# A change to a kernel

A Trainium2 kernel in Tile for eight cores. Each change is traced through the code before it is run; then its result is given, and at the end why.

## The reference

~~~python
import jax, jax.numpy as jnp
from jax import lax
import numpy as np
D_MODEL = 1024
BATCH = 1
SEQ = 512
DEPTH = 1
GRID_W = 64
N_HEADS = 16
HEAD_DIM = D_MODEL // N_HEADS
ATTN_WIDTH = N_HEADS * HEAD_DIM
WIN_ROWS = 8
WIN_COLS = 16
Q_COLS = 16
K_COLS = 32
N_CBLK = GRID_W // Q_COLS
LRU_WIDTH = D_MODEL
LRU_BLOCKS = 16
LRU_BLOCK = LRU_WIDTH // LRU_BLOCKS
LRU_C = 8.0
CONV_W = 4
CONV_LEFT = 2
D_FF = 2816
FFN_RES = 0.5
EPS = 1e-6
IN_WIDTH = 2 * LRU_WIDTH + 3 * ATTN_WIDTH + 2 * D_MODEL
kernel_name = 'hybrid_rglru_natten_macaron_block'
def _rmsnorm(x, g):
    xf = x.astype(jnp.float32)
    y = xf * lax.rsqrt(jnp.mean(xf * xf, axis=-1, keepdims=True) + EPS)
    return (y * g.astype(jnp.float32)).astype(x.dtype)
def _swiglu(h, w_gu, w_down):
    g, u = jnp.split(h @ w_gu, 2, axis=-1)
    return (jax.nn.silu(g) * u) @ w_down
def _centred_dwconv(x, w, b):
    S = x.shape[1]
    xp = jnp.pad(x, ((0, 0), (CONV_LEFT, CONV_W - 1 - CONV_LEFT), (0, 0)))
    y = b
    for k in range(CONV_W):
        y = y + xp[:, k:k + S] * w[k]
    return y
def _lin_combine(left, right):
    a1, b1 = left
    a2, b2 = right
    return a1 * a2, a2 * b1 + b2
def _rglru_scan(xc, w_gates, b_gates, lam):
    B_, S, W = xc.shape
    xb = xc.reshape(B_, S, LRU_BLOCKS, LRU_BLOCK)
    gates = jnp.einsum('bsni,gnio->gbsno', xb, w_gates.astype(jnp.float32)).reshape(2, B_, S, W)
    gates = gates + b_gates.astype(jnp.float32)[:, None, None, :]
    r = jax.nn.sigmoid(gates[0])
    i = jax.nn.sigmoid(gates[1])
    log_a = -LRU_C * r * jax.nn.softplus(-lam.astype(jnp.float32))
    a = jnp.exp(log_a)
    bx = jnp.sqrt(-jnp.expm1(2.0 * log_a)) * (i * xc)
    _, h = lax.associative_scan(_lin_combine, (a, bx), axis=1)
    return h
def _col_tables():
    qc = np.arange(GRID_W).reshape(N_CBLK, Q_COLS)
    kstart = np.clip(np.arange(N_CBLK) * Q_COLS - WIN_COLS // 2, 0, GRID_W - K_COLS)
    kc = kstart[:, None] + np.arange(K_COLS)[None, :]
    cs = np.clip(qc - WIN_COLS // 2, 0, GRID_W - WIN_COLS)
    valid = (kc[:, None, :] >= cs[:, :, None]) & (kc[:, None, :] < cs[:, :, None] + WIN_COLS)
    dc = np.clip(kc[:, None, :] - qc[:, :, None], -(WIN_COLS - 1), WIN_COLS - 1) + WIN_COLS - 1
    return kc, valid, dc
def _neighbourhood_attention(q, k, v, rpb):
    B_, S, H, Dh = q.shape
    rows = S // GRID_W
    kr = min(WIN_ROWS, rows)
    kc, valid, dc = _col_tables()
    kg = k.reshape(B_, rows, GRID_W, H, Dh)[:, :, kc]
    vg = v.reshape(B_, rows, GRID_W, H, Dh)[:, :, kc]
    qg = jnp.moveaxis(q.reshape(B_, rows, N_CBLK, Q_COLS, H, Dh), 1, 0)
    rpb32 = rpb.astype(jnp.float32)
    mask = valid[None, None, :, :, None, :]
    def row_block(args):
        r, q_r = args
        rs = jnp.clip(r - kr // 2, 0, rows - kr)
        k_r = lax.dynamic_slice_in_dim(kg, rs, kr, axis=1)
        v_r = lax.dynamic_slice_in_dim(vg, rs, kr, axis=1)
        s = jnp.einsum('bnqhd,brnkhd->bhnqrk', q_r, k_r, preferred_element_type=jnp.float32)
        dr = rs + jnp.arange(kr) - r + WIN_ROWS - 1
        bias = rpb32[:, dr][:, :, dc]
        s = s + jnp.transpose(bias, (0, 2, 3, 1, 4))[None]
        s = jnp.where(mask, s, -jnp.inf)
        shp = s.shape
        p = jax.nn.softmax(s.reshape(shp[:4] + (kr * K_COLS,)), axis=-1).reshape(shp)
        return jnp.einsum('bhnqrk,brnkhd->bnqhd', p.astype(v.dtype), v_r)
    o = lax.map(row_block, (jnp.arange(rows), qg))
    return jnp.moveaxis(o, 0, 1).reshape(B_, S, H * Dh)
def setup_float32(seed: int = 0) -> dict:
    key = jax.random.key(0)
    ks = jax.random.split(key, 20)
    f32 = jnp.float32
    nrm = lambda k, shape, s: jax.random.normal(k, shape, f32) * s
    u = jax.random.uniform(ks[10], (DEPTH, 2, LRU_WIDTH), f32, minval=0.9, maxval=0.999)
    sg = u ** (1.0 / LRU_C)
    lru_lambda = jnp.log(sg) - jnp.log1p(-sg)
    return {
        'x': jax.random.normal(ks[0], (BATCH, SEQ, D_MODEL), f32),
        'norm_ffn1': 1.0 + nrm(ks[1], (DEPTH, D_MODEL), 0.02),
        'w_ffn1_gu': nrm(ks[2], (DEPTH, D_MODEL, 2 * D_FF), D_MODEL ** -0.5),
        'w_ffn1_down': nrm(ks[3], (DEPTH, D_FF, D_MODEL), D_FF ** -0.5),
        'norm_mix': 1.0 + nrm(ks[4], (DEPTH, D_MODEL), 0.02),
        'w_in': nrm(ks[5], (DEPTH, D_MODEL, IN_WIDTH), D_MODEL ** -0.5),
        'conv_w': nrm(ks[6], (DEPTH, CONV_W, LRU_WIDTH), CONV_W ** -0.5),
        'conv_b': nrm(ks[7], (DEPTH, LRU_WIDTH), 0.01),
        'lru_w_gates': nrm(ks[8], (DEPTH, 2, 2, LRU_BLOCKS, LRU_BLOCK, LRU_BLOCK), LRU_BLOCK ** -0.5),
        'lru_b_gates': nrm(ks[9], (DEPTH, 2, 2, LRU_WIDTH), 0.1),
        'lru_lambda': lru_lambda,
        'q_norm': 1.0 + nrm(ks[11], (DEPTH, HEAD_DIM), 0.02),
        'k_norm': 1.0 + nrm(ks[12], (DEPTH, HEAD_DIM), 0.02),
        'rel_pos_bias': nrm(ks[13], (DEPTH, N_HEADS, 2 * WIN_ROWS - 1, 2 * WIN_COLS - 1), 0.1),
        'w_out': nrm(ks[14], (DEPTH, D_MODEL, D_MODEL), D_MODEL ** -0.5),
        'norm_ffn2': 1.0 + nrm(ks[15], (DEPTH, D_MODEL), 0.02),
        'w_ffn2_gu': nrm(ks[16], (DEPTH, D_MODEL, 2 * D_FF), D_MODEL ** -0.5),
        'w_ffn2_down': nrm(ks[17], (DEPTH, D_FF, D_MODEL), D_FF ** -0.5),
    }
def reference_float32(x, norm_ffn1, w_ffn1_gu, w_ffn1_down, norm_mix, w_in, conv_w, conv_b,
              lru_w_gates, lru_b_gates, lru_lambda, q_norm, k_norm, rel_pos_bias, w_out,
              norm_ffn2, w_ffn2_gu, w_ffn2_down):
    B_, S, _ = x.shape
    splits = list(np.cumsum([LRU_WIDTH, LRU_WIDTH, ATTN_WIDTH, ATTN_WIDTH, ATTN_WIDTH, D_MODEL]))
    for l in range(DEPTH):
        x = x + FFN_RES * _swiglu(_rmsnorm(x, norm_ffn1[l]), w_ffn1_gu[l], w_ffn1_down[l])
        h = _rmsnorm(x, norm_mix[l])
        xr, gr, q, k, v, ga, gb = jnp.split(h @ w_in[l], splits, axis=-1)
        xc = _centred_dwconv(xr, conv_w[l], conv_b[l]).astype(jnp.float32)
        h_fwd = _rglru_scan(xc, lru_w_gates[l, 0], lru_b_gates[l, 0], lru_lambda[l, 0])
        h_bwd = jnp.flip(_rglru_scan(jnp.flip(xc, 1), lru_w_gates[l, 1], lru_b_gates[l, 1],
                                     lru_lambda[l, 1]), 1)
        y_lru = ((h_fwd + h_bwd) * jax.nn.gelu(gr.astype(jnp.float32))).astype(x.dtype)
        q = _rmsnorm(q.reshape(B_, S, N_HEADS, HEAD_DIM), q_norm[l]) * (HEAD_DIM ** -0.5)
        k = _rmsnorm(k.reshape(B_, S, N_HEADS, HEAD_DIM), k_norm[l])
        v = v.reshape(B_, S, N_HEADS, HEAD_DIM)
        y_att = _neighbourhood_attention(q, k, v, rel_pos_bias[l]).astype(x.dtype)
        y = jax.nn.sigmoid(ga) * y_lru + jax.nn.sigmoid(gb) * y_att
        x = x + y @ w_out[l]
        x = x + FFN_RES * _swiglu(_rmsnorm(x, norm_ffn2[l]), w_ffn2_gu[l], w_ffn2_down[l])
    return x
_drawn_inputs = setup_float32
def setup_float32(seed=0):
    import zlib
    import numpy as np
    out = dict(_drawn_inputs(seed))
    spreads = {}
    factors = {'norm_ffn1': 5.866,
     'norm_mix': 6.441,
     'lru_b_gates': 4.611,
     'q_norm': 8.0,
     'k_norm': 8.0,
     'rel_pos_bias': 26.106,
     'norm_ffn2': 24.843,
     'conv_b': 5.657}
    for name, (base, spread) in spreads.items():
        noise = np.random.default_rng([zlib.crc32(name.encode()), seed]).standard_normal(out[name].shape)
        drawn = base * np.exp(spread * noise) if base else spread * noise
        out[name] = __import__('jax').numpy.asarray(drawn.astype(out[name].dtype))
    for name, factor in factors.items():
        out[name] = (out[name] * factor).astype(out[name].dtype)
    return out
def setup_inputs():
    return {k: jnp.asarray(v).astype(jnp.bfloat16) for k, v in setup_float32(0).items()}
def reference(**inputs):
    out = reference_float32(**{k: v.astype(jnp.float32) for k, v in inputs.items()})
    return jax.tree.map(lambda v: v.astype(jnp.bfloat16), out)
~~~

## The kernel

This version passes the check below. Parts that the changes do not touch are left out, as marked.

~~~python
import concourse.bass as bass
import concourse.tile as tile
from concourse import mybir
_AX = ("core_a", "core_b", "hbm")
S = 512
D = 1024
FF = 2816
FFC = FF // 8
NH = 2
W = S // NH
CA = 254
MT = [128, 128, 96]
# ... lines 13 to 16 left out
BF = mybir.dt.bfloat16
# ... lines 18 to 23 left out
SET_RSQ = "abs_reciprocal_sqrt_and_small"
SET_SILU = "silu_and_others"
SET_EXP = "exp_and_others"
SET_LN = "natural_log_exp_and_others"
KS = [0, 8, 24, 32]
KIND = [0, 1, 1, 2]
G_XR, G_GR, G_Q, G_K, G_V, G_GA, G_GB = range(7)
# ... lines 31 to 44 left out
def nat(ap, h):
    return ap.rearrange("p (r h c) -> p h r c", h=NH, c=64 // NH)[:, h]
def rc(ap):
    return ap.rearrange("p (r c) -> p r c", c=64 // NH)
def r64(ap):
    return ap.rearrange("p (r c) -> p r c", c=64)
def kernel(tc: tile.TileContext, ins: dict, outs: list) -> None:
# ... lines 52 to 60 left out
    ):
# ... lines 62 to 66 left out
            return pp.tile([128, 8, 128], BF, name="tp", tag="tp", bufs=2)
# ... lines 68 to 84 left out
        win = [cp.tile([128, 8, 128], BF, name=f"win{g}") for g in range(7)]
# ... lines 86 to 100 left out
        def load_win(g):
            nc.sync.dma_start(out=win[g][:], in_=wiv[:, :, g, bass.ds(pid * 128, 128)])
# ... lines 103 to 105 left out
        idn = ctile([128, 128], BF, "idn")
# ... lines 107 to 111 left out
        tiny = ctile([128, 1], F32, "tiny")
        gmix_b = ctile([128, 1], BF, "gmix_b")
        gff2_b = ctile([128, 1], BF, "gff2_b")
        convb_b = ctile([128, 1], BF, "convb_b")
        convw_b = ctile([128, 4], BF, "convw_b")
        bg_b = ctile([128, 2, 2], BF, "bg_b")
        lam_b = ctile([128, 2], BF, "lam_b")
# ... lines 119 to 124 left out
        convb = ctile([128, 1], F32, "convb")
        convw = ctile([128, 4], F32, "convw")
        qkn = ctile([128, 2], F32, "qkn")
        hbg = ctile([128, 2, 2], F32, "hbg")
        lam = ctile([128, 2], F32, "lam")
        la = ctile([128, 2], F32, "la")
        sp4 = ctile([128, 2], F32, "sp4")
        dg = ctile([128, 4, 128], BF, "dg")
        TB = 265
        tbr = ctile([128, 2, TB], BF, "tbr")
# ... lines 135 to 151 left out
        xTg = ctile([128, S], F32, "xTg")
        act = [[[ctile([MT[t], W], BF, f"act{f}_{h}_{t}") for t in range(3)] for h in range(NH)] for f in range(2)]
        part1 = [ctile([128, 8, W], BF, f"part1_{h}") for h in range(NH)]
        hT = [sp.tile([128, 8, W], BF, name=f"hT{h}") for h in range(NH)]
# ... lines 156 to 159 left out
        rstd1b = sp.tile([128, S], F32, name="rstd1b")
        coll = tc.collective(replica_groups=[list(range(8))], shared_outs=shared, sems=len(shared))
        man = tc.manual_schedule(engines={ET.PE, ET.Activation, ET.SP, ET.Pool, ET.DVE})
        with coll as cc, man:
# ... lines 164 to 171 left out
            def warm(n, cols=128):
                w_ = mm()
                for i in range(n):
                    nc.tensor.matmul(
                        w_[:, 0:cols], lhsT=onesm[:],
                        rhs=onesm[:].unsqueeze(1).broadcast_to([128, cols // 128, 128]), start=True, stop=True,
                    )
            def gu_load(wt, src, k0, k1):
# ... lines 180 to 185 stand in the diff
            load_x(2)
            load_x(3)
# ... lines 188 to 197 stand in the diff
            )
            nc.gpsimd.iota(pi[:], pattern=[[0, 1]], base=0, channel_multiplier=1)
            nc.gpsimd.iota(kki[:], pattern=[[1, 32]], base=0, channel_multiplier=0)
            nc.vector.memset(epsq[:], EPS)
            nc.vector.memset(nln4[:], -LN4)
            nc.vector.memset(tiny[:], 1e-30)
# ... lines 204 to 207 left out
            nc.vector.memset(bd1[:], 0.0)
            nc.vector.memset(bd1[0:64, 0:64], 1.0)
            nc.vector.memset(bd1[64:128, 64:128], 1.0)
            nc.vector.tensor_copy(out=idf[:], in_=idn[:])
# ... lines 212 to 218 stand in the diff
                    compare_op=ALU.is_equal, fill=0.0,
                )
                nc.gpsimd.dma_start(out=convw_b[:], in_=ins["conv_w"][0].rearrange("k p -> p k"))
                nc.gpsimd.dma_start(out=rp_dr[:].rearrange("(h f) -> h f", h=2), in_=rp_sb[:])
                nc.gpsimd.dma_start(out=convb_b[:], in_=pcol(ins["conv_b"][0]))
                nc.gpsimd.dma_start(out=bg_b[:], in_=ins["lru_b_gates"][0].rearrange("d g p -> p d g"))
# ... lines 225 to 233 left out
                nc.gpsimd.dma_start(out=tbr[:], in_=tb_dr[:].rearrange("h p j -> p h j"))
                for j, nm in enumerate(("q_norm", "k_norm")):
                    for n in range(2):
                        nc.sync.dma_start(out=qkn_b[n * 64 : n * 64 + 64, j : j + 1], in_=pcol(ins[nm][0]))
                nc.sync.dma_start(out=gff2_b[:], in_=pcol(ins["norm_ffn2"][0]))
            warm(22)
            gps = mm()
            for k in range(8):
                nc.tensor.matmul(
# ... lines 243 to 248 stand in the diff
                for k in range(8):
                    nc.tensor.transpose(tp[:, k, :], xt[i][:, k * 128 : k * 128 + 128], idn[:])
                sl = slice(j * 128, j * 128 + 128)
                nc.vector.tensor_tensor(
                    out=hT[h][:, 0:split, sl], in0=tp[:, 0:split, :],
                    in1=g1T[:, 0:split].unsqueeze(2).broadcast_to([128, split, 128]), op=ALU.mult,
                )
                for k in range(split, 8):
                    nc.scalar.activation(out=hT[h][:, k, sl], in_=tp[:, k, :], func=AF.Copy, scale=g1T[:, k : k + 1])
            def x_sq(i):
                sqj = sp.tile([128, D], BF, name="sqj", bufs=1)
                nc.scalar.activation(out=sqj[:], in_=xt[i][:], func=AF.Square, accum_out=ms[:, i : i + 1])
            def x_rs(h):
                sl = slice(2 * h, 2 * h + 2)
                nc.scalar.activation(
                    out=rs1[:, sl], in_=ms[:, sl], func=AF.Abs_reciprocal_sqrt, scale=1.0 / D, bias=epsq[:]
                )
            def x_bc(h):
                p_ = mm()
                for j in range(2):
                    i = 2 * h + j
                    nc.tensor.matmul(
                        p_[:, j * 128 : j * 128 + 128], lhsT=rs1[:, i : i + 1].broadcast_to([128, 128]), rhs=idf[:],
                        start=True, stop=True,
                    )
                nc.scalar.copy(out=rstd1b[:, h * W : h * W + W], in_=p_[:, 0:W])
# ... lines 275 to 297 left out
            def mask_consts():
# ... lines 299 to 301 left out
                nc.vector.tensor_scalar(out=lo[:, 0:1], in0=qq[:], scalar1=-8.0, scalar2=0.0, op0=ALU.add, op1=ALU.max)
                nc.vector.tensor_copy(out=lo[:, 1:2], in_=qq[:])
                nc.vector.tensor_scalar(out=lo[:, 2:3], in0=qq[:], scalar1=8.0, scalar2=16.0, op0=ALU.add, op1=ALU.min)
                for j in range(3):
                    nc.vector.tensor_scalar(out=msk[:, j, :], in0=kk[:], scalar1=lo[:, j : j + 1], scalar2=None, op0=ALU.subtract)
                nc.vector.tensor_scalar(out=pen[:], in0=msk[:], scalar1=0.0, scalar2=-1e30, op0=ALU.is_lt, op1=ALU.mult)
                nc.vector.tensor_scalar(out=msk[:], in0=msk[:], scalar1=16.0, scalar2=-1e30, op0=ALU.is_ge, op1=ALU.mult)
                nc.vector.tensor_tensor(out=pen[:], in0=pen[:], in1=msk[:], op=ALU.add)
# ... lines 310 to 322 left out
                    for t in range(3):
                        for u in range(2):
                            gu_mm(P6[t][u], wgu1, hT[0], k, t, u)
            gu0(0, 4)
# ... lines 327 to 337 stand in the diff
                p_ = tpf()
                for j in range(2):
                    i = 2 * h + j
                    nc.tensor.matmul(
                        p_[:, j * 128 : j * 128 + 128], lhsT=rs1[:, i : i + 1].broadcast_to([128, 128]), rhs=idf[:],
                        start=True, stop=True,
                    )
                nc.scalar.copy(out=rstd1b[:, h * W : h * W + W], in_=p_[:, 0:W])
            rb = [rstd1b[:, h * W : h * W + W] for h in range(NH)]
            for t in range(3):
                gu_evac(0, 0, t, *P6[t], rb[0])
            def down1(h, s2s, last):
                for s2 in s2s:
                    p_ = mm()
                    for j in range(2):
                        s = 2 * s2 + j
                        for t in range(3):
                            nc.tensor.matmul(
                                p_[:, j * W : j * W + W], lhsT=wd1[: MT[t], t, s * 128 : s * 128 + 128],
# ... lines 357 to 359 left out
                    if s2 % 2 == 0:
                        nc.scalar.copy(out=dst, in_=p_[:])
                    else:
                        nc.vector.tensor_copy(out=dst, in_=p_[:])
                if last:
                    ag(recv1[h][:], part1[h][:], rearrange="R p S c -> S p R c")
            def sum1(h):
                sl = slice(h * W, h * W + W)
                p_ = mm()
                for r in range(8):
                    nc.tensor.matmul(p_[:, 0:W], lhsT=idn[:], rhs=recv1[h][:, r, :], start=(r == 0), stop=(r == 7))
                nc.vector.scalar_tensor_tensor(
                    out=x1b[h][:], in0=p_[:, 0:W], scalar=gmix[:], in1=xTg[:, sl], op0=ALU.mult, op1=ALU.add
                )
                ag(x1g[h][:], x1b[h][:], repeat="R p c -> S p R c")
                nc.vector.tensor_tensor(out=x1[:, sl], in0=p_[:, 0:W], in1=xT[:, sl], op=ALU.add)
                sq = wp.tile([128, W], BF, name="sq")
                nc.scalar.activation(out=sq[:], in_=x1[:, sl], func=AF.Square)
                return sq
            def ss_col(i, sq):
                pss = tpf()
                for j in range(2):
                    nc.tensor.matmul(
                        pss[:, j : j + 1], lhsT=sq[:, j * 128 : j * 128 + 128], rhs=ones_col[:], start=True, stop=True
                    )
                ss = wp.tile([128, 2], F32, name="ssc_s")
                nc.vector.tensor_copy(out=ss[:], in_=pss[:, 0:2])
                ag(ssc[i][:], ss[:], repeat="R p c -> S p R c")
                return ss
            def rstd_col(i):
                m_ = wp.tile([128, 2], F32, name="msc")
                nc.vector.tensor_reduce(out=m_[:], in_=ssc[i][:].rearrange("p r c -> p c r"), axis=AX.X, op=ALU.add)
                nc.vector.tensor_scalar(out=m_[:], in0=m_[:], scalar1=1.0 / D, scalar2=EPS, op0=ALU.mult, op1=ALU.add)
# ... lines 393 to 399 stand in the diff
                        p_[:, j * 128 : j * 128 + 128], lhsT=q_[:, j : j + 1].broadcast_to([128, 128]), rhs=idf[:],
# ... lines 401 to 407 stand in the diff
                nc.tensor.matmul(pb[:, 0:TB], lhsT=jdn[:], rhs=tbr[:, hh, :], start=True, stop=True)
                if eng is nc.gpsimd:
                    pbs = wp.tile([128, TB], BF, name="pbs", bufs=1)
                    nc.scalar.copy(out=pbs[:], in_=pb[:, 0:TB])
                    pb = pbs
                for j in range(3):
                    o = 16 - 8 * j
                    eng.tensor_tensor(
                        out=biasM[:, j, hh, :].rearrange("p (g r k) -> p r g k", r=8, g=2),
                        in0=bass.AP(tensor=pb[:].tensor, offset=pb[:, o : o + 1].offset, ap=[list(pb[:].ap[0]), [31, 8], [16, 2], [1, 16]]),
# ... lines 418 to 431 stand in the diff
            bias_tab(1, nc.vector)
            tp = tpt()
            for i in range(4):
                nc.tensor.transpose(tp[:, i, :], xt[i][:, bass.ds(pid_pe * 128, 128)], idn[:])
            nc.vector.tensor_copy(out=gmix[:], in_=gmix_b[:])
# ... lines 437 to 458 stand in the diff
            nc.vector.tensor_scalar(
                out=qkn[:, 0:1], in0=qkn_b[:, 0:1], scalar1=0.125, scalar2=None, op0=ALU.mult
            )
# ... lines 462 to 487 stand in the diff
            th = mtile("th", F32, (128, 2, S))
            a_ = mtile("a", F32, (128, 2, S))
            a2 = mtile("a2", F32, (128, 2, S))
# ... lines 491 to 497 stand in the diff
                nc.scalar.activation(out=dst, in_=dst, func=AF.Exp, scale=-0.5)
            def proj(h, g):
                p_ = mm()
                for k in range(8):
                    nc.tensor.matmul(
                        p_[:, 0:W], lhsT=win[g][:, k, :], rhs=x1g[h][:, k, :], start=(k == 0), stop=(k == 7)
                    )
                return p_
            def evac(h, dst, p_, off=0, eng=None):
                (eng or nc.vector).tensor_tensor(
                    out=dst[:, off + h * W : off + h * W + W], in0=p_[:, 0:W], in1=rstd[h][:], op=ALU.mult
                )
            def r64b(ap):
                return ap.rearrange("p (r b c) -> p b r c", b=4, c=16)
            def bb(ap):
                return ap.rearrange("p (b rc) -> p b rc", b=4)
            def blk(t_, h):
                return t_[:].rearrange("p (b rc) -> p b rc", b=4)[:, :, 64 * h : 64 * h + 64]
# ... lines 516 to 520 left out
            def evac_v(h, p_):
                nc.vector.tensor_tensor(
                    out=blk(vE, h).rearrange("p b (r c) -> p b r c", c=16), in0=r64b(p_[:, 0:W]), in1=r64b(rstd[h][:]), op=ALU.mult
                )
                odd(vO, vE, h)
# ... lines 526 to 528 left out
            def qk_sq(h, p_):
                qs = wp.tile([128, W], F32, name="qs", bufs=4)
                nc.vector.tensor_tensor(
                    out=qs[:].rearrange("p (b r c) -> p b r c", b=4, c=16), in0=r64b(p_[:, 0:W]), in1=r64b(rstd[h][:]), op=ALU.mult
                )
                q2 = wp.tile([128, W], BF, name="q2", bufs=4)
                nc.scalar.activation(out=q2[:], in_=qs[:], func=AF.Square)
                return qs, q2
            def qk_bd(pq, which, q2):
                nc.tensor.matmul(pq[:, which * W : which * W + W], lhsT=bd1[:], rhs=q2[:], start=True, stop=True)
            def qk_norm(h, qs, ks, rq):
                for dst, p0, p1 in ((qz[0], 0, 64), (qz[1], 64, 128)):
                    nc.vector.scalar_tensor_tensor(
                        out=blk(dst, h)[p0:p1], in0=bb(qs[p0:p1, :]), scalar=qkn[p0:p1, 0:1],
                        in1=bb(rq[p0:p1, 0:W]), op0=ALU.mult, op1=ALU.mult,
                    )
                nc.vector.scalar_tensor_tensor(
                    out=blk(kE, h), in0=bb(ks[:]), scalar=qkn[:, 1:2], in1=bb(rq[:, W : 2 * W]), op0=ALU.mult, op1=ALU.mult,
                )
                odd(kO, kE, h)
            def qk_rs(pq):
                rq = wp.tile([128, 2 * W], F32, name="rq", bufs=2)
                rsqrt(rq[:], pq[:], 1.0 / 64)
                return rq
            CH = [slice(0, CA), slice(CA, S)]
            def conv(c):
                sl = CH[c]
                n = sl.stop - sl.start
                pc = mm()
                for k in range(4):
                    nc.tensor.matmul(
                        pc[:, 0:n], lhsT=dg[:, k, :], rhs=xr[:, sl.start + k : sl.stop + k], start=(k == 0), stop=(k == 3)
                    )
# ... lines 562 to 568 stand in the diff
                r = []
                for g in range(2):
                    pg = mm()
                    nc.tensor.matmul(pg[:, 0:n], lhsT=wgt[:, d, g, :], rhs=xc[:, sl], start=True, stop=True)
                    r.append(pg)
                return r
            def gates_act(c, d, pgs):
                sl = CH[c]
                n = sl.stop - sl.start
                for g, t_ in ((0, tr), (1, ti)):
                    nc.scalar.activation(
                        out=t_[:, d, sl], in_=pgs[g][:, 0:n], func=AF.Tanh, scale=0.5, bias=hbg[:, d, g : g + 1]
                    )
                nc.vector.tensor_scalar(
                    out=tr[:, d, sl], in0=tr[:, d, sl], scalar1=1.0, scalar2=sp4[:, d : d + 1], op0=ALU.add, op1=ALU.mult
                )
            def lru_a(c):
                sl = CH[c]
                nc.scalar.activation(out=a_[:, :, sl], in_=tr[:, :, sl], func=AF.Exp, scale=-1.0)
                nc.gpsimd.tensor_tensor(out=a2[:, :, sl], in0=a_[:, :, sl], in1=a_[:, :, sl], op=ALU.mult)
                nc.scalar.activation(out=th[:, :, sl], in_=tr[:, :, sl], func=AF.Tanh)
            def lru_c(c):
                sl = CH[c]
# ... lines 592 to 598 stand in the diff
                nc.vector.scalar_tensor_tensor(
                    out=a2[:, :, sl], in0=a2[:, :, sl], scalar=1.0, in1=th[:, :, sl], op0=ALU.add, op1=ALU.mult
                )
            def lru_s1(c):
                nc.scalar.activation(out=a2[:, :, CH[c]], in_=a2[:, :, CH[c]], func=AF.Ln, bias=tiny[:])
            def lru_s2(c):
                nc.scalar.activation(out=a2[:, :, CH[c]], in_=a2[:, :, CH[c]], func=AF.Exp, scale=0.5, bias=nln4[:])
            def lru_b(c, eng):
                sl = CH[c]
                eng.tensor_tensor(out=ti[:, :, sl], in0=a2[:, :, sl], in1=ti[:, :, sl], op=ALU.mult)
            def scan(d, c=None):
                kw = dict(op0=ALU.mult, op1=ALU.add)
                if d == 0:
                    sl = CH[c]
                    nc.vector.tensor_tensor_scan(
                        out=hd[0][:, sl], data0=a_[:, 0, sl], data1=ti[:, 0, sl],
                        initial=0.0 if c == 0 else hd[0][:, CA - 1 : CA], **kw
                    )
                else:
                    nc.vector.tensor_tensor_scan(
                        out=hd[1][:, ::-1], data0=a_[:, 1][:, ::-1], data1=ti[:, 1][:, ::-1], initial=0.0, **kw
                    )
# ... lines 621 to 634 left out
            def gg(h):
                sl = hs(h)
                nc.vector.scalar_tensor_tensor(
                    out=gl[:, sl], in0=tga[:, sl], scalar=1.0, in1=gl[:, sl], op0=ALU.add, op1=ALU.mult
                )
            def gtanh(t_, h):
                sl = hs(h)
                nc.scalar.activation(out=t_[:, sl], in_=t_[:, sl], func=AF.Tanh, scale=0.5)
            yb = [cp.tile([128, W], BF, name=f"yb{h}") for h in range(NH)]
            i2 = idn[:].unsqueeze(1).broadcast_to([128, 2, 128])
            def att_s(b):
                kd, j0 = KIND[b], KS[b] // 8
                kt = kO if j0 % 2 else kE
                ps = mm()
                nc.tensor.matmul(ps[:], lhsT=idn[:], rhs=biasM[:, kd].rearrange("p a b -> p (a b)"), start=True, stop=False)
                for hh in range(2):
                    nc.tensor.matmul(
                        ps[:, hh * 256 : hh * 256 + 256],
                        lhsT=qz[hh][:, b * 128 : b * 128 + 128], rhs=kt[:, (j0 // 2) * 128 : (j0 // 2) * 128 + 256],
                        start=False, stop=(hh == 1),
                    )
                return ps
            def att_m(ps):
                nm = wp.tile([128, 2], BF, name="nm", bufs=4)
                nc.vector.tensor_reduce(
                    out=nm[:], in_=ps[:].rearrange("p (a k) -> p a k", a=2), axis=AX.X, op=ALU.max, negate=True
                )
                return nm
            def att_p(b, nm):
# ... lines 664 to 668 left out
                for hh in range(2):
                    for g in range(2):
                        o = (hh * 2 + g) * 128
                        nc.tensor.matmul(
                            pT_[:, o : o + 128], lhsT=grp(kE, kO, j0 + 2 * g),
                            rhs=qz[hh][:, b * 128 : b * 128 + 128], start=False, stop=False,
                        )
                for hh in range(2):
                    nc.tensor.matmul(
                        pT_[:, hh * 256 : hh * 256 + 256].rearrange("p (g q) -> p g q", g=2),
                        lhsT=nm[:, hh : hh + 1].broadcast_to([128, 128]), rhs=i2, start=False, stop=(hh == 1),
                    )
                pe = wp.tile([128, 4, 128], BF, name="pe", bufs=4)
                nc.scalar.activation(out=pe[:].rearrange("p a b -> p (a b)"), in_=pT_[:], func=AF.Exp)
                return pe
            def att_o(b, pe):
                k0 = KS[b]
                po = mm()
                for hh in range(2):
                    for g in range(2):
                        nc.tensor.matmul(
                            po[:, hh * 65 : hh * 65 + 65], lhsT=pe[:, hh * 2 + g, :], rhs=vP[:, k0 // 8 + 2 * g, hh, :],
                            start=(g == 0), stop=(g == 1),
                        )
                return po
            def att_n(po):
# ... lines 695 to 841 stand in the diff
            sqs = []
            for h in range(NH):
                sl = hs(h)
# ... lines 845 to 847 left out
                nc.vector.scalar_tensor_tensor(
                    out=rc(x2b[h][:]), in0=rc(p2[:, 0:W]), scalar=hgff2[:], in1=nat(x1s[:], h), op0=ALU.mult, op1=ALU.add
                )
                ag(x2g[h][:], x2b[h][:], repeat="R p c -> S p R c")
                nc.vector.scalar_tensor_tensor(
                    out=rc(x2[:, sl]), in0=rc(p2[:, 0:W]), scalar=0.5, in1=nat(x1[:], h), op0=ALU.mult, op1=ALU.add
                )
                sq = wp.tile([128, W], BF, name="sq")
                nc.scalar.activation(out=sq[:], in_=x2[:, sl], func=AF.Square)
                sqs.append(sq)
            for h in range(NH):
                ss_col(2 + h, sqs[h])
            x2r = cp.tile([128, S], BF, name="x2r")
            nc.gpsimd.tensor_copy(out=x2r[:], in_=x2[:])
            def gu2_mm(h, t):
                pg, pu = mm(), mm()
                for u, p_ in ((0, pg), (1, pu)):
                    for k in range(8):
                        gu_mm(p_, wgu2, x2g[h], k, t, u)
                return pg, pu
            def down2(h, j):
                q = 2 * h + j
                part2 = cp.tile([128, 8, 128], BF, name=f"part2_{q}")
                for fh in range(2):
                    p_ = mm()
# ... lines 873 to 884 left out
            def sum2(q):
                h, j = q // 2, q % 2
                po = mm()
                c0 = h * W + j * 128
# ... lines 889 to 925 left out
~~~

## The check

Each version is built for the chip and then run in the instruction-level simulator with its race detector on. The run must end, and the outputs must be finite and agree with the reference within bounds. A version can fail by a data race, a semaphore race, a deadlock, NaN or inf, wrong values, a read of memory that it has not written, or a refusal by the build. The simulator fills memory that was never written with NaN and refuses most reads of bytes that still belong to an earlier tile. Tile gives a tile its slot at its first write; tiles of one tag take their slots in the order in which the code first writes them, while other ready work may be reordered; a deadlock over slots is found when the kernel is built. The race detector takes semaphore waits and drains, with what follows from them, as order. Queue order serves between TensorE's matmuls and transposes, except in the row-tile case below; on another engine it does not order a compute instruction's write after an earlier compute instruction's read, whatever the distance. It also counts as data races, when nothing orders them, two engines on one PSUM bank and 32-partition quadrant, reads included; two matmuls from different row tiles of one tiling mode into one bank and quadrant; and two Pool instructions in which different Q7 cores both read or both write the same 16 partitions, the cores being counted from each operand's start partition. A wait on an engine's compute instruction covers its earlier compute instructions. Most reads of SBUF or PSUM bytes last written under another tensor's name are refused, padding included.

## Change 1, to the kernel above

~~~diff
--- before.py
+++ after.py
@@ -180,6 +180,8 @@
                 load_gu(wt, src, k0, k1)
             load_x(0)
             nc.scalar.dma_start(out=g1r[:], in_=ins["norm_ffn1"][0:1, :])
+            with nc.allow_non_contiguous_dma(reason="tiny"):
+                nc.scalar.dma_start(out=lam_b[:], in_=ins["lru_lambda"][0].rearrange("d p -> p d"))
             load_x(1)
             load_gu(wgu1, ins["w_ffn1_gu"], 0, 2)
             load_gu(wgu1, ins["w_ffn1_gu"], 2, 4)
@@ -188,10 +190,10 @@
             load_gu(wgu1, ins["w_ffn1_gu"], 4, 6)
             load_gu(wgu1, ins["w_ffn1_gu"], 6, 8)
             load_wd(wd1, ins["w_ffn1_down"])
-            for g in (G_XR, G_Q, G_K, G_GR, G_GA, G_GB):
+            for g in (G_XR, G_Q, G_K, G_GR):
                 load_win(g)
             nc.vector.memset(onesm[:], 1.0)
-            nc.scalar.preload_act_table_set(SET_RSQ)
+            nc.scalar.preload_act_table_set(SET_LN)
             nc.gpsimd.affine_select(
                 out=idn[:], in_=onesm[:], pattern=[[1, 128]], base=0, channel_multiplier=-1,
                 compare_op=ALU.is_equal, fill=0.0,
@@ -212,7 +214,6 @@
             wgv = ins["lru_w_gates"][0].rearrange("d g n i o -> n i d g o")
             with nc.allow_non_contiguous_dma(reason="tiny"):
                 nc.gpsimd.dma_start(out=rp_sb[:, 16 : 16 + 465], in_=ins["rel_pos_bias"][0].rearrange("h a b -> h (a b)"))
-                nc.gpsimd.dma_start(out=lam_b[:], in_=ins["lru_lambda"][0].rearrange("d p -> p d"))
                 nc.gpsimd.dma_start(out=gmix_b[:], in_=pcol(ins["norm_mix"][0]))
                 nc.gpsimd.affine_select(
                     out=jdn[:], in_=onesm[:], pattern=[[1, 128]], base=-127, channel_multiplier=1,
@@ -243,6 +244,11 @@
                     gps[:, k : k + 1], lhsT=g1r[0:1, k * 128 : k * 128 + 128], rhs=onesm[0:1, 0:1], start=True, stop=True
                 )
             nc.vector.tensor_copy(out=g1T[:], in_=gps[:, 0:8])
+            nc.vector.tensor_scalar(out=lam[:], in0=lam_b[:], scalar1=-1.0, scalar2=None, op0=ALU.mult)
+            nc.vector.tensor_tensor(out=la[:], in0=lam[:], in1=lam_b[:], op=ALU.min)
+            nc.scalar.activation(out=la[:], in_=la[:], func=AF.Exp)
+            nc.scalar.activation(out=la[:], in_=la[:], func=AF.Ln, bias=1.0)
+            nc.scalar.preload_act_table_set(SET_RSQ)
             def x_t(i, split):
                 h, j = i // 2, i % 2
                 tp = tpt()
@@ -327,11 +333,6 @@
             x_t(2, 8)
             gu0(4, 6)
             x_t(3, 8)
-            nc.vector.tensor_scalar(out=lam[:], in0=lam_b[:], scalar1=-1.0, scalar2=None, op0=ALU.mult)
-            nc.vector.tensor_tensor(out=la[:], in0=lam[:], in1=lam_b[:], op=ALU.min)
-            nc.scalar.preload_act_table_set(SET_LN)
-            nc.scalar.activation(out=la[:], in_=la[:], func=AF.Exp)
-            nc.scalar.activation(out=la[:], in_=la[:], func=AF.Ln, bias=1.0)
             gu0(6, 8)
             nc.scalar.preload_act_table_set(SET_SILU)
             for h in range(2):
@@ -393,7 +394,7 @@
                 q_ = wp.tile([128, 2], F32, name="rsc")
                 nc.gpsimd.tensor_tensor(out=q_[:], in0=m_[:], in1=mhalf[:], op=ALU.pow)
                 return q_
-            def rstd_bc(q_):
+            def rstd_bc(q_, act_=False):
                 p_ = tpf()
                 for j in range(2):
                     nc.tensor.matmul(
@@ -401,7 +402,10 @@
                         start=True, stop=True,
                     )
                 r = wp.tile([128, W], F32, name="rstd", bufs=3)
-                nc.vector.tensor_copy(out=r[:], in_=p_[:, 0:W])
+                if act_:
+                    nc.scalar.copy(out=r[:], in_=p_[:, 0:W])
+                else:
+                    nc.vector.tensor_copy(out=r[:], in_=p_[:, 0:W])
                 return r
             def bias_tab(hh, eng):
                 pb = mm()
@@ -418,14 +422,19 @@
                         in1=pen[:, j, :].rearrange("p (g k) -> p g k", g=2).unsqueeze(1).broadcast_to([128, 8, 2, 16]),
                         op=ALU.add,
                     )
-            def bias_t(j):
+            def bias_mm(j):
                 tp = tpt()
                 for hh in range(2):
                     for g in range(2):
                         nc.tensor.transpose(tp[:, 2 * hh + g, :], biasM[:, j, hh, g * 128 : g * 128 + 128], idn[:])
+                return tp
+            def bias_cp(j, tp):
                 nc.scalar.copy(out=biasT[:, j].rearrange("p a b c -> p (a b) c"), in_=tp[:, 0:4, :])
             gu(0, 1, 0, wgu1, hT[1], rb[1])
             gu(0, 1, 1, wgu1, hT[1], rb[1])
+            for g in (G_GA, G_GB):
+                nc.gpsimd.tensor_copy(out=win[g][0:1, 0, 0:1], in_=tbr[0:1, 0, 0:1])
+                load_win(g)
             down1(0, range(2), False)
             bias_tab(0, nc.gpsimd)
             down1(0, range(2, 4), True)
@@ -437,22 +446,6 @@
             nc.vector.tensor_copy(out=xT[:], in_=tp[:, 0:4, :].rearrange("p a b -> p (a b)"))
             nc.vector.tensor_scalar(out=xTg[:], in0=xT[:], scalar1=gmix[:], scalar2=None, op0=ALU.mult)
             gu(0, 1, 2, wgu1, hT[1], rb[1])
-            nc.vector.tensor_copy(out=convb[:], in_=convb_b[:])
-            nc.vector.tensor_copy(out=convw[:], in_=convw_b[:])
-            nc.vector.tensor_scalar(out=hbg[:], in0=bg_b[:], scalar1=0.5, scalar2=None, op0=ALU.mult)
-            for k in range(4):
-                nc.vector.tensor_scalar(
-                    out=dg[:, k, :], in0=idn[:], scalar1=convw[:, k : k + 1], scalar2=None, op0=ALU.mult
-                )
-            nc.scalar.preload_act_table_set(SET_EXP)
-            bias_t(0)
-            sq_0 = sum1(0)
-            bias_t(1)
-            down1(1, range(2), False)
-            s0 = ss_col(0, sq_0)
-            nc.vector.tensor_copy(out=win[G_V][0:1, 0, 0:1], in_=s0[0:1, 0:1])
-            load_win(G_V)
-            down1(1, range(2, 4), True)
             nc.vector.tensor_scalar(out=lam[:], in0=lam[:], scalar1=0.0, scalar2=None, op0=ALU.max)
             nc.vector.tensor_tensor(out=sp4[:], in0=lam[:], in1=la[:], op=ALU.add)
             nc.vector.tensor_scalar(out=sp4[:], in0=sp4[:], scalar1=4.0, scalar2=None, op0=ALU.mult)
@@ -462,26 +455,37 @@
             nc.vector.tensor_copy(out=qkn[:, 1:2], in_=qkn_b[:, 1:2])
             nc.vector.tensor_copy(out=gff2[:], in_=gff2_b[:])
             nc.vector.tensor_scalar(out=hgff2[:], in0=gff2[:], scalar1=0.5, scalar2=None, op0=ALU.mult)
+            nc.vector.tensor_copy(out=convb[:], in_=convb_b[:])
+            nc.vector.tensor_copy(out=convw[:], in_=convw_b[:])
+            nc.vector.tensor_scalar(out=hbg[:], in0=bg_b[:], scalar1=0.5, scalar2=None, op0=ALU.mult)
+            for k in range(4):
+                nc.vector.tensor_scalar(
+                    out=dg[:, k, :], in0=idn[:], scalar1=convw[:, k : k + 1], scalar2=None, op0=ALU.mult
+                )
+            nc.scalar.preload_act_table_set(SET_EXP)
+            bt0 = bias_mm(0)
+            sq_0 = sum1(0)
+            down1(1, range(1), False)
+            s0 = ss_col(0, sq_0)
+            nc.vector.tensor_copy(out=win[G_V][0:1, 0, 0:1], in_=s0[0:1, 0:1])
+            load_win(G_V)
+            down1(1, range(1, 4), True)
+            bias_cp(0, bt0)
             spool.__exit__(None, None, None)
             mpool = tc.sbuf_pool(name="mix", bufs=1, reuse_waits="tile")
             mp = mpool.__enter__()
             def mtile(name, dt=F32, shape=(128, S)):
                 return mp.tile(list(shape), dt, name=name)
             xr = mtile("xr", BF, (128, S + 4))
-            nc.gpsimd.memset(xr[:, 0:2], 0.0)
-            nc.gpsimd.memset(xr[:, S + 2 : S + 4], 0.0)
             gl = mtile("gl")
             gin = mtile("gin")
             tga = mtile("tga")
             tgb = mtile("tgb")
             qz = [mtile(f"qz{hh}", BF) for hh in range(2)]
-            nc.gpsimd.memset(qz[0][64:128, :], 0.0)
-            nc.gpsimd.memset(qz[1][0:64, :], 0.0)
             kE = mtile("kE", BF)
             kO = mtile("kO", BF, (128, 384))
             vE = mtile("vE", BF)
             vO = mtile("vO", BF, (128, 384))
-            xcf = mtile("xcf")
             xc = mtile("xc", BF)
             tr = mtile("tr", F32, (128, 2, S))
             ti = mtile("ti", F32, (128, 2, S))
@@ -491,7 +495,6 @@
             hd = [mtile(f"hd{d}") for d in range(2)]
             yl = hd[0]
             vP = mtile("vP", BF, (128, 7, 2, 65))
-            nc.gpsimd.memset(vP[:, :, :, 64:65], 1.0)
             rstd = [None, None]
             def rsqrt(dst, src, scale):
                 nc.scalar.activation(out=dst, in_=src, func=AF.Ln, scale=scale, bias=epsq[:])
@@ -562,7 +565,6 @@
                 nc.vector.tensor_scalar(
                     out=xc[:, sl], in0=pc[:, 0:n], scalar1=convb[:], scalar2=None, op0=ALU.add
                 )
-                nc.scalar.activation(out=xcf[:, sl], in_=pc[:, 0:n], func=AF.Identity, bias=convb[:])
             def gates_mm(c, d):
                 sl = CH[c]
                 n = sl.stop - sl.start
@@ -592,7 +594,7 @@
                 n = sl.stop - sl.start
                 nc.vector.scalar_tensor_tensor(
                     out=ti[:, :, sl], in0=ti[:, :, sl], scalar=1.0,
-                    in1=xcf[:, sl].unsqueeze(1).broadcast_to([128, 2, n]), op0=ALU.add, op1=ALU.mult,
+                    in1=xc[:, sl].unsqueeze(1).broadcast_to([128, 2, n]), op0=ALU.add, op1=ALU.mult,
                 )
             def lru_w(c):
                 sl = CH[c]
@@ -695,147 +697,157 @@
                 rsm = wp.tile([128, 2], F32, name="rsm")
                 pov = po[:, 0:130].rearrange("p (a d) -> p a d", a=2)
                 nc.vector.reciprocal(out=rsm[:].unsqueeze(2), in_=pov[:, :, 64:65])
-                on = wp.tile([128, 2, 64], BF, name="on")
+                on = wp.tile([128, 2, 64], BF, name="on", bufs=4)
                 for hh in range(2):
                     nc.scalar.activation(out=on[:, hh], in_=pov[:, hh, 0:64], func=AF.Copy, scale=rsm[:, hh : hh + 1])
                 tp = tpt()
                 nc.tensor.transpose(tp[:, 0, :], on[:].rearrange("p a d -> p (a d)"), idn[:])
                 return tp
+            ya = [mtile(f"ya{h}", F32, (128, W)) for h in range(NH)]
             def att_y(b, tp):
-                ya = wp.tile([128, 128], F32, name="ya")
                 c0 = 16 * b
                 r16 = lambda ap: ap.rearrange("p (r c) -> p r c", c=16)
                 nc.vector.scalar_tensor_tensor(
-                    out=r16(ya[:]), in0=r64(tgb[:])[:, :, c0 : c0 + 16], scalar=1.0, in1=r16(tp[:, 0, :]), op0=ALU.add, op1=ALU.mult
-                )
-                h = b // 2
-                ybv = rc(yb[h][:])[:, :, 16 * (b % 2) : 16 * (b % 2) + 16]
-                nc.vector.tensor_tensor(out=ybv, in0=r16(ya[:]), in1=r64(yl[:])[:, :, c0 : c0 + 16], op=ALU.add)
+                    out=rc(ya[b // 2][:])[:, :, 16 * (b % 2) : 16 * (b % 2) + 16],
+                    in0=r64(tgb[:])[:, :, c0 : c0 + 16], scalar=1.0, in1=r16(tp[:, 0, :]), op0=ALU.add, op1=ALU.mult
+                )
+            def att_f(h):
+                nc.vector.tensor_tensor(out=rc(yb[h][:]), in0=rc(ya[h][:]), in1=nat(yl[:], h), op=ALU.add)
             def yl_of(h, eng):
                 v = lambda t_: nat(t_[:], h)
                 eng.tensor_tensor(out=v(hd[0]), in0=v(hd[0]), in1=v(hd[1]), op=ALU.add)
                 eng.tensor_tensor(out=v(yl), in0=v(hd[0]), in1=v(gl), op=ALU.mult)
             rc0 = rstd_col(0)
+            nc.gpsimd.memset(xr[:, 0:2], 0.0)
+            nc.gpsimd.memset(xr[:, S + 2 : S + 4], 0.0)
+            nc.gpsimd.memset(qz[0][64:128, :], 0.0)
+            nc.gpsimd.memset(qz[1][0:64, :], 0.0)
+            nc.gpsimd.memset(vP[:, :, :, 64:65], 1.0)
             p_xr0 = proj(0, G_XR)
+            rstd[0] = rstd_bc(rc0, True)
+            evac(0, xr, p_xr0, 2)
             p_q0 = proj(0, G_Q)
-            rstd[0] = rstd_bc(rc0)
-            evac(0, xr, p_xr0, 2)
             qs0, q20 = qk_sq(0, p_q0)
+            bt1 = bias_mm(1)
+            conv(0)
+            sq_1 = sum1(1)
+            bias_cp(1, bt1)
+            g00 = gates_mm(0, 0)
+            g01 = gates_mm(0, 1)
             p_k0 = proj(0, G_K)
+            gates_act(0, 0, g00)
             ks0, k20 = qk_sq(0, p_k0)
-            sq_1 = sum1(1)
-            conv(0)
-            p_gr0 = proj(0, G_GR)
             s1 = ss_col(1, sq_1)
+            gates_act(0, 1, g01)
             nc.vector.tensor_copy(out=wo[0:1, 0, 0:1], in_=s1[0:1, 0:1])
             nc.sync.dma_start(out=wo[:], in_=ins["w_out"][0].rearrange("(k p) c -> p k c", p=128))
             load_gu(wgu2, ins["w_ffn2_gu"], 0, 4)
             load_gu(wgu2, ins["w_ffn2_gu"], 4, 8)
             load_wd(wd2, ins["w_ffn2_down"])
-            g00 = gates_mm(0, 0)
-            g01 = gates_mm(0, 1)
+            p_gr0 = proj(0, G_GR)
+            rc1 = rstd_col(1)
             evac(0, gl, p_gr0)
-            gates_act(0, 0, g00)
-            gates_act(0, 1, g01)
+            lru_a(0)
             gelu_a(0)
+            lru_c(0)
             p_ga0 = proj(0, G_GA)
-            rc1 = rstd_col(1)
-            lru_a(0)
-            lru_c(0)
             evac(0, tga, p_ga0)
             gelu_b(0)
             gtanh(tga, 0)
-            nc.scalar.preload_act_table_set(SET_LN)
-            p_xr1 = proj(1, G_XR)
-            p_q1 = proj(1, G_Q)
-            rstd[1] = rstd_bc(rc1)
-            lru_w(0)
-            evac(1, xr, p_xr1, 2)
-            qs1, q21 = qk_sq(1, p_q1)
-            p_k1 = proj(1, G_K)
+            p_gb0 = proj(0, G_GB)
+            evac(0, tgb, p_gb0)
+            gtanh(tgb, 0)
             pq0 = tpf()
             qk_bd(pq0, 0, q20)
             qk_bd(pq0, 1, k20)
+            rstd[1] = rstd_bc(rc1, True)
+            nc.scalar.preload_act_table_set(SET_LN)
+            lru_w(0)
+            p_xr1 = proj(1, G_XR)
+            p_q1 = proj(1, G_Q)
+            evac(1, xr, p_xr1, 2)
             rq0 = qk_rs(pq0)
+            lru_s1(0)
+            qs1, q21 = qk_sq(1, p_q1)
+            lru_s2(0)
+            p_k1 = proj(1, G_K)
             ks1, k21 = qk_sq(1, p_k1)
-            lru_s1(0)
-            p_gb0 = proj(0, G_GB)
+            qk_norm(0, qs0, ks0, rq0)
+            lru_b(0, nc.gpsimd)
             conv(1)
-            evac(0, tgb, p_gb0)
             pq1 = tpf()
             qk_bd(pq1, 0, q21)
             qk_bd(pq1, 1, k21)
-            lru_s2(0)
             rq1 = qk_rs(pq1)
             nc.scalar.preload_act_table_set(SET_EXP)
-            qk_norm(0, qs0, ks0, rq0)
-            p_gr1 = proj(1, G_GR)
             p_v0 = proj(0, G_V)
             evac_v(0, p_v0)
-            qk_norm(1, qs1, ks1, rq1)
+            p_gr1 = proj(1, G_GR)
             g10 = gates_mm(1, 0)
             g11 = gates_mm(1, 1)
+            qk_norm(1, qs1, ks1, rq1)
             evac(1, gl, p_gr1)
             gates_act(1, 0, g10)
             gates_act(1, 1, g11)
+            p_v1 = proj(1, G_V)
             lru_a(1)
             lru_c(1)
+            evac_v(1, p_v1)
             gelu_a(1)
-            p_v1 = proj(1, G_V)
-            evac_v(1, p_v1)
             p_ga1 = proj(1, G_GA)
-            evac(1, tga, p_ga1)
             ps0 = att_s(0)
             p_gb1 = proj(1, G_GB)
-            evac(1, tgb, p_gb1)
             nm0 = att_m(ps0)
+            evac(1, tga, p_ga1)
             gelu_b(1)
             gtanh(tga, 1)
+            evac(1, tgb, p_gb1)
+            gtanh(tgb, 1)
             ps1 = att_s(1)
+            nm1 = att_m(ps1)
+            lru_w(1)
+            pe0 = att_p(0, nm0)
             tpv = tpt()
             for j in range(7):
                 nc.tensor.transpose(tpv[:, j, :], grp(vE, vO, j), idn[:])
-            nc.scalar.copy(
+            nc.scalar.preload_act_table_set(SET_LN)
+            pe1 = att_p(1, nm1)
+            ps2 = att_s(2)
+            ps3 = att_s(3)
+            lru_s1(1)
+            lru_s2(1)
+            scan(0, 0)
+            nc.vector.tensor_copy(
                 out=vP[:, :, :, 0:64], in_=tpv[:, 0:7, :].rearrange("p j (a d) -> p j a d", a=2)
             )
-            gtanh(tgb, 0)
-            gtanh(tgb, 1)
-            nc.scalar.preload_act_table_set(SET_LN)
-            lru_w(1)
-            pe0 = att_p(0, nm0)
-            nm1 = att_m(ps1)
-            lru_s1(1)
-            lru_s2(1)
-            pe1 = att_p(1, nm1)
-            bias_t(2)
-            ps2 = att_s(2)
+            nm2 = att_m(ps2)
             gg(0)
-            gg(1)
-            lru_b(0, nc.gpsimd)
+            po0 = att_o(0, pe0)
+            bt2 = bias_mm(2)
             lru_b(1, nc.vector)
             scan(1)
-            scan(0, 0)
             scan(0, 1)
-            nm2 = att_m(ps2)
-            po0 = att_o(0, pe0)
             tp0 = att_n(po0)
             po1 = att_o(1, pe1)
+            bias_cp(2, bt2)
+            pe2 = att_p(2, nm2)
             yl_of(0, nc.vector)
-            yl_of(1, nc.gpsimd)
             tp1 = att_n(po1)
-            pe2 = att_p(2, nm2)
-            ps3 = att_s(3)
             att_y(0, tp0)
+            nm3 = att_m(ps3)
             att_y(1, tp1)
+            att_f(0)
             ag(yg[0][:], yb[0][:], repeat="R p c -> S p R c")
-            nm3 = att_m(ps3)
+            pe3 = att_p(3, nm3)
             po2 = att_o(2, pe2)
-            pe3 = att_p(3, nm3)
+            gg(1)
+            yl_of(1, nc.vector)
             tp2 = att_n(po2)
             po3 = att_o(3, pe3)
             att_y(2, tp2)
             tp3 = att_n(po3)
             att_y(3, tp3)
+            att_f(1)
             ag(yg[1][:], yb[1][:], repeat="R p c -> S p R c")
             nc.scalar.preload_act_table_set(SET_SILU)
             nc.vector.tensor_scalar(out=x1s[:], in0=x1[:], scalar1=gff2[:], scalar2=None, op0=ALU.mult)
~~~

### Trace

1. Hunks in order.
- `lam_b` moves from a Pool DMA to an Activation-queue DMA. `G_GA` and `G_GB` leave the early `load_win` loop. The first preload becomes `SET_LN`.
- `lam`, `la`, Exp and Ln move ahead of `x_t`, followed by a `SET_RSQ` preload.
- `rstd_bc` gains `act_`, which chooses the engine that writes `r`.
- `bias_t` splits into `bias_mm` (a `tp` tile) and `bias_cp` (its evacuation). `win[G_GA]` and `win[G_GB]` get a Pool touch and then a load.
- The constants around `sp4`, `convb` and `dg` are reordered. `bt0` is held over `sum1(0)` and `down1(1, ...)`.
- The `xr`, `qz` and `vP` memsets move after `rc0`. `xcf` is deleted and `lru_c` reads `xc`.
- `on` gets `bufs=4`. `ya` becomes two `mtile`s of [128, 256]. `att_y` splits off `att_f`.
- The main sequence is reordered. In particular `scan(0, 0)` moves up, `gg(1)` moves below `yl_of(0, ...)`, and `yl_of(1)` goes from Pool to DVE.

2. `lam_b` and the tables. The chain is DMA to `lam_b`, then DVE `lam = -lam_b`, `la = min(lam, lam_b)`, then Exp and Ln on `la`. The DMA stands above all readers in code order and `lam_b` is a tile, so the semaphores are generated. ln and exp share `natural_log_exp_and_others`, as the Trainium skill's ScalarE page lists. `SET_RSQ` is preloaded before the printed call sites of the row statistics that remain visible. `sp4` later reads `lam` and `la`, both written. Nothing is lost here.

3. Late loads of `win[G_GA]` and `win[G_GB]`. The Pool copy reads `tbr[0:1, 0, 0:1]`, which `nc.gpsimd.dma_start(out=tbr[:], ...)` wrote earlier in the code. The load overwrites the touched element as a tracked write after write. The first reader, `proj(0, G_GA)`, comes much later. Both copy operands are BF16 in SBUF, legal for Pool. The order is closed by the tile dependency on `win[g]`.

4. The `tp` tag, `bufs=2`. Does holding `bt0` or `bt1` starve it? The allocator `tpf` is left out; taking the worse case, that it shares the tag:
- `bt0` live, `ss_col(0)` takes the second slot and its `tensor_copy` frees it. `bias_cp(0, bt0)` is before `rstd_bc(rc0, True)`.
- `rstd_bc` frees by its ACT copy. `bt1` is freed by `bias_cp(1, bt1)` before `ss_col(1)`.
- `pq0` and the `rstd_bc(rc1, True)` tile make two. `pq1` comes after `qk_rs(pq0)`.
- `tpv` is freed by the DVE copy into `vP`, before `bt2`. `bt2` and `tp0` make two. `bias_cp(2, bt2)` stands before `tp1`.
At most two are live at each allocation, with every release earlier in code than the third allocation, so no cycle forms.

5. PSUM `mm` slots; the count is in left-out lines, though `P6` holds six at once. Peaks: `g00`, `g01` (four tiles) plus `p_k0` make five before `gates_act(0, 0, g00)`. Around `p_gr1`, `g10`, `g11` there are again five before `evac(1, gl, p_gr1)`. Later, `p_ga1`, `ps0`, `p_gb1` make three. Six suffice.

6. Convolution halo. `conv(0)` reads `xr[:, k : 254 + k]`, up to column 256 inclusive at k=3. `evac(0, xr, p_xr0, 2)` wrote 2 to 257 and the Pool memset wrote 0 and 1. `conv(1)` reads columns 254 to 514, of which 514 is the other memset and 258 to 513 come from `evac(1, xr, p_xr1, 2)`, issued above it. The moved memsets stand before both readers.

7. `xc` in place of `xcf`. Is `xc` written before `lru_c(0)`? `conv(0)` writes `xc[:, 0:254]`; `lru_c(0)` follows. A BF16 `in1` beside FP32 operands is converted on VectorE. This costs a rounding of about 2^-9, in line with the BF16 matmul inputs.

8. `scan(0, 0)` early. It reads `a_[:, 0, 0:254]` and `ti[:, 0, 0:254]`. `lru_w(0)`, `lru_s1(0)`, `lru_s2(0)`, `lru_b(0, nc.gpsimd)` all precede it. `scan(1)` reads both chunks and follows `lru_b(1, nc.vector)`. `scan(0, 1)` takes `hd[0][:, 253:254]`, written. These are in order.

9. `att_f`. `att_y(0)` writes local columns 0 to 15 of each 32-wide row in `ya[0]`, `att_y(1)` 16 to 31; then `att_f(0)` reads all 256. `att_y(2)` and `att_y(3)` fill `ya[1]` likewise. Each is filled in full before it is read.

10. `gg(1)` after `yl_of(0)`. Which columns of `gl` does each touch? `gg(h)` works on `gl[:, sl]` with `sl = hs(h)`. The definition of `hs` is left out, yet `gtanh(tga, 0)` runs right after `evac(0, tga, p_ga0)`, which writes only `tga[:, 0:256]`; `gtanh(tga, 1)` runs after `evac(1, ...)`, which writes 256 to 511. So the printed uses put `hs(0)` in tokens 0 to 255 and `hs(1)` in 256 to 511: grid rows 0 to 3 and rows 4 to 7.
`yl_of(h)` uses `nat(t_[:], h)`, that is `"p (r h c) -> p h r c"` with h=2, c=32. For `S = 512`, r counts 8. So `yl_of(0)` reads columns 0 to 31 of all eight rows: `gl` at 0–31, 64–95, ..., 448–479. The halves cross.

11. The values at that point. The old order had `gg(0)`, `gg(1)` and only then `yl_of`. Now the order is `gg(0)`, ..., `yl_of(0, nc.vector)`, `att_y(0)`, `att_y(1)`, `att_f(0)`, the `ag` of `yb[0]`, then `gg(1)`. At `yl_of(0)`, row 0 (tokens 0–31) has its factor. Row 4 (tokens 256–287) and row 7 (448–479) hold `gl` after `gelu_b(1)` without `(tga + 1)`. `yl = hd[0] * gl` there lacks the gate `1 + tanh(ga/2)`, equal to `2*sigmoid(ga)`. The later `gg(1)` alters `gl` only and never revisits `yl`. `yb[0]` has already been handed to `ag`.
For `yl_of(1)` both calls precede it, so `yb[1]` is right.

12. Is this a race or an unwritten read instead? `gl` at 256–511 was written by `evac(1, gl, p_gr1)` and the gelu steps, so it is finite. `gg(1)` is later in code on DVE and its write after the read is tracked. The dependency simply follows the code order, which is the wrong order.

13. Size. 128 of the 512 tokens on all 128 channels of every core are affected. `norm_mix` is scaled by 6.441 against `w_in` of spread `D_MODEL ** -0.5`, so `ga` spreads over several units and its sigmoid is mostly near 0 or 1. The kernel acts as though it were 0.5. The gelu factor is equally large, so a large error passes through `w_out` into the residual and into the second feed-forward part.

14. Weighing. Slots, halo, scan and table order close on printed lines. The one fault found is certain on every schedule: `yl_of(0)` uses rows 4 to 7 of `gl` before `gg(1)`. The forecast is a run that ends with finite outputs that disagree with the reference.

Verdict before the run: it gives wrong values (chance of passing: 5 in 100).

### Result

The version gave wrong values.

~~~text
AssertionError: relative error 3.922092e-01 > 2e-2
assert 0.3922091613698954 < 0.02
~~~

## Trying a fix

Steps 10 and 11 already found this fault: `yl_of(0, nc.vector)` reads rows 4 to 7 of `gl` before `gg(1)` multiplies them by `tga + 1`. The relative error of 3.922092e-01 against the bound 2e-2 fits that missing gate in `yb[0]`. A repair has to put `gg(1)` above `yl_of(0, nc.vector)`.

~~~diff
--- before.py
+++ after.py
@@ -832,4 +832,5 @@
             bias_cp(2, bt2)
             pe2 = att_p(2, nm2)
+            gg(1)
             yl_of(0, nc.vector)
             tp1 = att_n(po1)
@@ -841,5 +842,4 @@
             pe3 = att_p(3, nm3)
             po2 = att_o(2, pe2)
-            gg(1)
             yl_of(1, nc.vector)
             tp2 = att_n(po2)
~~~

With `gg(1)` above `yl_of(0, nc.vector)`, all eight rows of `gl` carry the gate before either half of `yl` is formed. `gtanh(tga, 1)` and `gelu_b(1)` stand earlier, so its inputs are ready. The move allocates no tile and stays on VectorE. What remains is a second value error that the first hid, such as the rounding of `xc`, or a race not yet reported; both look unlikely. Chance of passing: 88 in 100.

The patched version passed the check.

The run confirms the order of `gg(1)` and `yl_of(0, nc.vector)` as the fault; the patched version was not run on a chip. The patch cures it, giving up the late place of `gg(1)`, which now precedes `att_f(0)` and the `ag` of `yb[0]`. The cause's "has to put `gg(1)` above" is too strong: `gg(h)` cut through `nat` would also gate what `yl_of(h)` reads. No other printed place needs mending.

## Why change 1 failed

The deciding rule is that tracked dependencies on one tile keep the order in which the code writes the operations, so a read placed before a write takes the older value. Before the change, both `gg` calls stood above both `yl_of` calls, and the differing cuts did no harm. The order is in the program itself, so the factor would be missing on a chip too; not run there.

The trace in hindsight. Step 10 decided it by setting the `hs` halves against the `nat` halves; step 11 followed the missing factor into `yb[0]`. Both hold. Step 10's "right after" is loose: `gelu_b(0)` stands between `evac(0, tga, p_ga0)` and `gtanh(tga, 0)`. The pair `evac(0, tgb, p_gb0)` and `gtanh(tgb, 0)` is adjacent and gives the same inference. Step 5's "Six suffice" rests on left-out allocations, step 4 on an assumed tag for `tpf`, step 10 on an inferred `hs`, and step 2 on statistics calls that are not printed. Step 14's "close on printed lines" is therefore too strong for the slots and the table order. The patched version moves `gg(1)` alone and passes, which bears out the inferred `hs`. It keeps the new holds, `xc` and the early `scan(0, 0)`, so those doubts are settled for the check only.

To carry over. When an elementwise step is moved past a consumer, compare which elements each call covers: halves with the same index may be cut differently, here contiguous token halves against column halves of every grid row.
